# A change to a kernel

A Trainium2 kernel in Tile. Each change is traced through the code before it is run; then its result is given, and at the end why.

## The inputs

From the reference program:

~~~python
D_MODEL = 1024
BATCH = 1
SEQ = 256
DEPTH = 2
GRID_W = 64
CTX_LEN = 256
EPS = 1e-6
GLA_HEADS = 4
GLA_DK = 64
GLA_DV = 128
GLA_GATE_RANK = 16
GLA_GATE_NORM = 16.0
GLA_CHUNK = 64
MLA_HEADS = 4
MLA_NOPE = 128
MLA_ROPE = 64
MLA_V = 128
MLA_Q_RANK = 256
MLA_KV_RANK = 128
MLA_SCALE = (MLA_NOPE + MLA_ROPE) ** -0.5
ROPE_BASE = 10000.0
Q_BLOCK = 128
GLA_QK_W = GLA_HEADS * GLA_DK
GLA_V_W = GLA_HEADS * GLA_DV
MLA_V_W = MLA_HEADS * MLA_V
D_MIX = GLA_V_W + MLA_V_W
IN_PARTS = (('gla_q', GLA_QK_W), ('gla_k', GLA_QK_W), ('gla_v', GLA_V_W),
            ('gla_gf', GLA_GATE_RANK), ('gla_gb', GLA_GATE_RANK), ('gla_r', GLA_V_W),
            ('mla_cq', MLA_Q_RANK), ('mla_ckv', MLA_KV_RANK), ('mla_kr', MLA_ROPE))
D_IN = sum(w for _, w in IN_PARTS)
ALL_PARTS = tuple(n for n, _ in IN_PARTS)
CTX_STATE_PARTS = ('gla_k', 'gla_v', 'gla_gf', 'gla_gb', 'mla_ckv', 'mla_kr')
D_FF_DENSE = 2816
N_EXPERTS = 8
TOP_K = 2
D_FF_EXPERT = 3584
N_MOE = DEPTH // 2
def setup_inputs(seed: int = 0) -> dict:
    key = jax.random.key(seed)
    ks = iter(jax.random.split(key, 32))
    nrm = lambda shape, scale: jax.random.normal(next(ks), shape, jnp.float32) * scale
    gain = lambda shape: 1.0 + 0.02 * jax.random.normal(next(ks), shape, jnp.float32)
    D = D_MODEL
    return {
        'x': nrm((BATCH, SEQ, D), 1.0),
        'c': nrm((BATCH, D), 1.0),
        'ctx': nrm((BATCH, CTX_LEN, D), 1.0),
        'c_ctx': nrm((D,), 1.0),
        'w_mod': nrm((DEPTH, D, 6 * D), 0.5 * D ** -0.5),
        'b_mod': nrm((DEPTH, 6 * D), 0.02),
        'ln1_g': gain((DEPTH, D)),
        'ln2_g': gain((DEPTH, D)),
        'w_in': nrm((DEPTH, D, D_IN), D ** -0.5),
        'w_gla_g2': nrm((DEPTH, 2, GLA_GATE_RANK, GLA_QK_W), GLA_GATE_RANK ** -0.5),
        'b_gla_g2': nrm((DEPTH, 2, GLA_QK_W), 0.1),
        'gla_norm_g': gain((DEPTH, GLA_DV)),
        'mla_q_norm_g': gain((DEPTH, MLA_Q_RANK)),
        'w_uq': nrm((DEPTH, MLA_Q_RANK, MLA_HEADS * (MLA_NOPE + MLA_ROPE)), MLA_Q_RANK ** -0.5),
        'mla_kv_norm_g': gain((DEPTH, MLA_KV_RANK)),
        'w_ukv': nrm((DEPTH, MLA_KV_RANK, MLA_HEADS * (MLA_NOPE + MLA_V)), MLA_KV_RANK ** -0.5),
        'w_out': nrm((DEPTH, D_MIX, D), D_MIX ** -0.5),
        'ffn_w_gate': nrm((N_DENSE, D, D_FF_DENSE), D ** -0.5),
        'ffn_w_up': nrm((N_DENSE, D, D_FF_DENSE), D ** -0.5),
        'ffn_w_down': nrm((N_DENSE, D_FF_DENSE, D), D_FF_DENSE ** -0.5),
        'router_w': nrm((N_MOE, D, N_EXPERTS), D ** -0.5),
        'exp_w_gate': nrm((N_MOE, N_EXPERTS, D, D_FF_EXPERT), D ** -0.5),
        'exp_w_up': nrm((N_MOE, N_EXPERTS, D, D_FF_EXPERT), D ** -0.5),
        'exp_w_down': nrm((N_MOE, N_EXPERTS, D_FF_EXPERT, D), D_FF_EXPERT ** -0.5),
        'final_norm_g': gain((D,)),
    }
def setup_inputs(seed=0):
    import zlib
    import numpy as np
    out = dict(_drawn_inputs(seed))
    spreads = {}
    factors = {'ln1_g': 4.993,
     'ln2_g': 4.263,
     'b_gla_g2': 4.007,
     'gla_norm_g': 6.498,
     'mla_q_norm_g': 8.0,
     'mla_kv_norm_g': 8.0,
     'final_norm_g': 2.855}
    for name, (base, spread) in spreads.items():
        noise = np.random.default_rng([zlib.crc32(name.encode()), seed]).standard_normal(out[name].shape)
        drawn = base * np.exp(spread * noise) if base else spread * noise
        out[name] = jnp.asarray(drawn.astype(out[name].dtype))
    for name, factor in factors.items():
        out[name] = (out[name] * factor).astype(out[name].dtype)
    return out
~~~

## The kernel

This version passes the check below. Parts that the changes do not touch are left out, as marked.

~~~python
from contextlib import ExitStack
import numpy as np
import concourse.bass as bass
import concourse.tile as tile
from concourse import mybir
from concourse._compat import with_exitstack
F32 = mybir.dt.float32
F32R = mybir.dt.float32r
U8 = mybir.dt.uint8
U32 = mybir.dt.uint32
I32 = mybir.dt.int32
AF = mybir.ActivationFunctionType
ALU = mybir.AluOpType
AX = mybir.AxisListType
PSUM = bass.MemoryType.PSUM
P = 128
KD = 8
EPS = 1e-6
BS = [64, 32, 16, 8, 4, 2, 1]
NLEV = len(BS)
SCALE = 192.0 ** -0.5
FT0 = 22
PARTS = [(0, 8), (8, 8), (16, 6)]
NE = 8
NCH = 7
LOGEXP = "natural_log_exp_and_others"
(C_O32, C_ID, C_BC, C_ONE, C_S32, C_M256, C_M128, C_PERM, C_DUP, C_DUPS, C_COS, C_SIN, C_END) = (
    0, 32, 160, 672, 800, 832, 864, 896, 1024, 1152, 1280, 1536, 1792)
M_TRI, M_IOTA, M_FOLD, M_SLOT, M_TURN, M_END = 0, 128, 488, 496, 500, 508
NS, MORE = 96, 1
V_BM, V_LN1, V_LN2, V_FIN, V_GLA, V_QN, V_KVN, V_C, V_END = 0, 96, 112, 128, 136, 138, 142, 144, 160
G_TM, G_KM, G_MK, G_END = 0, 1920, 2176, 2560
Q_W, K_W, E_W = 64 * NLEV, 64 * (NLEV - 1), 960
@with_exitstack
def backbone(ctx: ExitStack, tc: tile.TileContext, io, out, dbg=None, upto="all"):
    nc = tc.nc
    dbg = dbg or {}
    def dump(name, ap):
        if name in dbg:
            nc.sync.dma_start(dbg[name], ap)
    def pool(stack, name, bufs=1, **kw):
        return stack.enter_context(tc.tile_pool(name=name, bufs=bufs, reuse_waits="tile", **kw))
# ... lines 43 to 47 left out
    def bank(name, tag="pj"):
        return ps.tile([P, 512], F32, tag=tag, name=name, bufs=2)
    def log_exp_set():
        tc.keep_in_program_order(nc.scalar.preload_act_table_set(LOGEXP))
    log_exp_set()
    vec = cst.tile([P, V_END], F32, name="vec")
    nc.sync.dma_start(vec, io["vecs"])
    cf = cst.tile([P, C_END], F32, name="cf")
    nc.sync.dma_start(cf[:, :C_ID], io["cst"][:, :C_ID])
    ident = cf[:, C_ID:C_ID + P]
    one = cst.tile([P, 1], F32, name="one")
    nc.vector.memset(one, 1.0)
    eps = cst.tile([P, 1], F32, name="eps")
    nc.vector.memset(eps, EPS)
    def x_tile(name):
        return xp.tile([P, KD, 512], F32, tag="x", name=name)
    modT = [cst.tile([P, 48, 2], F32, name=f"modT{i}") for i in range(2)]
    nc.gpsimd.memset(modT[1], 0.0)
    lnneg = cst.tile([P, 40], F32, name="lnneg")
    nc.vector.tensor_scalar(lnneg, vec[:, V_LN1:V_GLA], -0.5, None, op0=ALU.mult)
    gneg = cst.tile([P, 8], F32, name="gneg")
    nc.vector.tensor_scalar(gneg, vec[:, V_GLA:V_C], -0.5, None, op0=ALU.mult)
    cs = cst.tile([P, KD, 38], F32, name="cs")
    nc.gpsimd.memset(cs, 0.0)
    sg = cst.tile([P, 16], F32, name="sg")
    def log_sigmoid(o, x):
        nc.scalar.activation(o, x, AF.Abs)
        nc.scalar.activation(o, o, AF.Exp, scale=-1.0)
        nc.scalar.activation(o, o, AF.Ln, bias=one)
        nc.vector.scalar_tensor_tensor(o, x, 0.0, o, op0=ALU.min, op1=ALU.subtract)
# ... lines 78 to 81 left out
    def mm3(o, ah, al, bh, bl, first, last):
        nc.tensor.matmul(o, ah, bh, start=first, stop=False)
        nc.tensor.matmul(o, ah, bl, start=False, stop=False)
        pe_last[:] = [nc.tensor.matmul(o, al, bh, start=False, stop=last).ins]
    def split(src, hi, lo, eng=None):
        nc.scalar.activation(hi, src, AF.Copy)
        (eng or nc.vector).tensor_sub(lo, src, hi.bitcast(F32))
    def rstd_of(ms, n, tp, tag, preload=False):
        ln = tp.tile([P, n], F32, tag="n1", name=f"ln_{tag}", bufs=1)
# ... lines 91 to 95 left out
        y = tp.tile([P, n], F32, tag="n2", name=f"y_{tag}", bufs=1)
        moe_in["exp"] = nc.scalar.activation(y, ln, AF.Exp, scale=-0.5).ins
        a = tp.tile([P, n], F32, tag="n1", name=f"a_{tag}", bufs=1)
        nc.vector.scalar_tensor_tensor(a, ms, EPS, y, op0=ALU.add, op1=ALU.mult)
        nc.vector.tensor_mul(a, a, y)
        r = tp.tile([P, n], F32, tag="n3", name=f"r_{tag}", bufs=1)
        nc.vector.scalar_tensor_tensor(r, a, -3.0, y, op0=ALU.add, op1=ALU.mult)
        return r
    def token_sums(sq, nt, n, col, tag):
        q = n // 4
        st_ = bank(f"st_{tag}", "t0")[:, :q]
        for k in range(nt):
            s = sq(k)
            for j in range(4):
                nc.tensor.matmul(st_[32 * j:32 * j + 32], cf[:, col:col + 32], s[:, q * j:q * j + q],
                                 start=k == 0, stop=k == nt - 1)
        return st_
    def token_rs(st_, tp, tag, preload=False):
        q = st_.shape[1]
        rq = rstd_of(st_, q, tp, tag, preload)
        bc = bank(f"ms_{tag}", "t0")[:, :4 * q]
        for j in range(4):
            nc.tensor.matmul(bc[:, q * j:q * j + q], cf[:, C_BC + P * j:C_BC + P * j + P], rq, start=True, stop=True)
        return bc
    def x_sums(xT, tag, sq):
        def square(k):
            s = sq(k)
            if k % 2:
                nc.scalar.activation(s, xT[:, k], AF.Square)
            else:
                nc.vector.tensor_mul(s, xT[:, k], xT[:, k])
            return s
        return token_sums(square, KD, 512, C_O32, tag)
    def x_rs(st_, r, tp, tag, preload=False):
        nc.scalar.activation(r, token_rs(st_, tp, tag, preload), AF.Copy)
        return r
    def scales(layer, which, later=False):
        a = cst.tile([P, 8, 2], F32, tag="A", name=f"A{layer}{which}", bufs=2)
# ... lines 134 to 136 left out
        def fill_in(h):
            nc.vector.scalar_tensor_tensor(a[:, h], m[:, o + 8 + h.start:o + 8 + h.stop, :], 1.0,
                                           ln[:, h, None].to_broadcast([P, 4, 2]), op0=ALU.add, op1=ALU.mult)
# ... lines 140 to 144 left out
    def hl_tiles(name):
        hi = [hm.tile([P, 4, 512], F32R, tag="hi", name=f"{name}hi{i}", bufs=2) for i in range(2)]
        lo = [hm.tile([P, 4, 512], F32R, tag="lo", name=f"{name}lo{i}", bufs=2) for i in range(2)]
        def at(tiles):
            get = lambda k: tiles[k // 4][:, k % 4]
            get.whole = tiles
            return get
        return at(hi), at(lo)
    def modulated(xT, n, rs, a, b, hi, lo, tp, tag, ks=range(KD)):
        for k in ks:
            f = tp.tile([P, 512], F32, tag="f", name=f"f_{tag}{k}", bufs=5)
# ... lines 156 to 172 left out
    glc = pool(pre, "glc")
    stream = pool(pre, "stream")
    def raw_tile(shape, name):
        return stream.tile(shape, F32, tag="raw", name=name, bufs=2)
    def w_split(src, n, name, eng=None, shape=None):
        hi = stream.tile([P, KD, P], F32R, tag="whi", name=f"{name}h", bufs=2)[:, :n]
        lo = stream.tile([P, KD, P], F32R, tag="wlo", name=f"{name}l", bufs=2)[:, :n]
        if shape:
            hi, lo = (v.rearrange("p (j k) c -> p j k c", **shape) for v in (hi, lo))
        split(src, hi, lo, eng)
        return hi, lo
    def mod_turn(m, chunks):
        layer, c = chunks[0]
        pm = stream.tile([P, 512], F32, tag="pm", name=f"pm{layer}_{c}", bufs=1)
        nc.scalar.activation(pm, m, AF.Copy)
        for s in range(4):
            pe_last[:] = [nc.tensor.transpose(m[:, s * P:(s + 1) * P], pm[:, s * P:(s + 1) * P], ident).ins]
        n = 2 * len(chunks)
        red = stream.tile([P, 4, 8], F32, tag="red", name=f"red{layer}_{c}", bufs=1)[:, :, :n]
        nc.vector.tensor_reduce(red, m.rearrange("p (s j r) -> p s r j", s=4, j=4)[:, :, :n, :], axis=AX.X, op=ALU.add)
        for i, (layer, c) in enumerate(chunks):
# ... lines 194 to 196 left out
    def mod_group(chunks, src=None, tag="pj"):
        m = bank(f"mod{chunks[0][0]}_{chunks[0][1]}", tag)
        big = src is not None
        for i, (layer, c) in enumerate(chunks):
            at = 6 - 2 * i
            for h in range(2 if big else 4):
                n = 4 if big else 2
                raw = (src or stream).tile([P, n, 512], F32, tag="rm", name=f"rm{layer}_{c}_{h}", bufs=None if big else 2)
                w = io["w_mod"][layer, c]
                if big:
                    nc.sync.dma_start(raw.rearrange("p (h j) f -> p h j f", h=2),
# ... lines 208 to 210 left out
                for j in range(n):
                    k = n * h + j
                    g = k % 4
                    ins = nc.tensor.matmul(m[32 * g:32 * g + 32, :], cs[:, k, at:at + 32], raw[:, j, :],
                                           start=i == 0 and k < 4, stop=i == len(chunks) - 1 and k >= 4)
            pe_last[:] = [ins.ins]
            yield
        mod_turn(m, chunks)
        yield
    def mod_sums(groups, src, tp):
        for items in groups:
            sums = {}
            for layer, c in dict.fromkeys(i[:2] for i in items):
                vs = [v for l_, c_, v in items if (l_, c_) == (layer, c)]
                for h in range(2):
                    raw = src.tile([P, 4, 512], F32, tag="rm", name=f"rm{layer}_{c}_{h}", bufs=None)
                    nc.sync.dma_start(raw.rearrange("p (h j) f -> p h j f", h=2),
                                      io["w_mod"][layer, c, 2 * h:2 * h + 2].rearrange("h p j f -> p h j f"))
                    for j in range(4):
                        k = 4 * h + j
                        for v in vs:
                            by = cs[:, k, 6 + v:7 + v]
                            if k == 0:
                                sums[layer, c, v] = tp.tile([P, 512], F32, tag="msum", name=f"ms{layer}_{c}_{v}", bufs=4)
                            o = sums[layer, c, v]
                            if k == 0:
                                nc.vector.tensor_scalar(o, raw[:, j, :], by, None, op0=ALU.mult)
                            else:
                                nc.vector.scalar_tensor_tensor(o, raw[:, j, :], by, o, op0=ALU.mult, op1=ALU.add)
                        yield
            layer, c, _ = items[0]
            m = bank(f"mod{layer}_{c}")
            for g, i in enumerate(items):
                nc.tensor.matmul(m[32 * g:32 * g + 32, :], cf[:, C_ONE:C_ONE + 32], sums[i], start=True, stop=True)
            pm = stream.tile([P, 512], F32, tag="pm", name=f"pm{layer}_{c}", bufs=1)
            nc.scalar.activation(pm, m, AF.Copy)
            for s in range(4):
                nc.tensor.transpose(m[:, s * P:(s + 1) * P], pm[:, s * P:(s + 1) * P], ident)
            turned = m.rearrange("p (s g r) -> p g s r", s=4, g=4)
            for g, (layer, c, v) in enumerate(items):
                b = V_BM + 48 * layer + 4 * c
                nc.vector.tensor_add(modT[layer][:, 4 * c:4 * c + 4, v], turned[:, g, :, 0], vec[:, b:b + 4])
            yield
    def mod_chunks(layer, groups, src=None):
        for g in groups:
            yield from mod_group([(layer, c) for c in g], src)
    def drain(steps):
        for _ in steps:
            pass
    xT = x_tile("x0")
    for h in range(2):
        nc.sync.dma_start(xT[:, 4 * h:4 * h + 4], io["xT"][:, 4 * h:4 * h + 4])
    nc.sync.dma_start(cf[:, C_ID:C_ONE], io["cst"][:, C_ID:C_ONE])
    rs0 = glc.tile([P, 512], F32, tag="tmr", name="rs0", bufs=1)
    boot = ExitStack()
    start = boot.enter_context(tc.tile_pool(name="start", bufs=6, side=SIDE_R, reuse_waits="tile"))
    x_rs(x_sums(xT, "l0", lambda k: start.tile([P, 512], F32, tag="sq", name=f"sq0{k}", bufs=2)), rs0, start, "l0")
    drain(mod_group([(0, 0), (0, 2)], start, "t2"))
    w_first = []
    def load_first(i):
        w_first.append(raw_tile([P, 2, KD, P], f"rw0_{2 * i}"))
        nc.sync.dma_start(w_first[i], io["w_in"][0, i].rearrange("p (j k c) -> p j k c", j=2, c=P))
    load_first(0)
    tmr = glc.tile([P, 2, E_W], F32R, tag="tmr", name="tmr", bufs=1)
    kmr = glc.tile([P, 2, P], F32R, name="kmr")
    mask = glc.tile([P, 6, 64], U8, name="mask")
    def gla_constants(tp):
        raw = tp.tile([P, G_KM], F32, tag="gcr", name="gcr", bufs=1)
        nc.sync.dma_start(raw, io["gcst"][:, G_TM:G_KM])
        nc.gpsimd.tensor_copy(tmr.rearrange("p a b -> p (a b)"), raw)
        raw = tp.tile([P, G_KM], F32, tag="gcr", name="gcr2", bufs=1)[:, :G_END - G_KM]
        nc.sync.dma_start(raw, io["gcst"][:, G_KM:])
        nc.gpsimd.tensor_copy(kmr.rearrange("p a b -> p (a b)"), raw[:, :G_MK - G_KM])
        nc.gpsimd.tensor_copy(mask.rearrange("p a b -> p (a b)"), raw[:, G_MK - G_KM:])
    def layer_mix(layer, xT, x_src, fill, end, begun=None):
        ctx_on = layer == 0
        NQ = 512 if ctx_on else 256
        with ExitStack() as ll:
# ... lines 289 to 291 left out
            w2 = act.tile([P, 512], F32, tag="w2", name="w2", bufs=1)
            nc.sync.dma_start(w2[64:97], io["w2"][:, layer])
            kc = act.tile([P, 512], F32, tag="kc", name="kc", bufs=1)
            cq = act.tile([P, 2, 512], F32, name="cq")
            ckv = act.tile([P, 512], F32, name="ckv")
# ... lines 297 to 299 left out
            def proj_first():
                oo = [bank(f"pj0_{t}", ("pj", "t1")[t // 2]) for t in range(4)]
                def cut(p_, i):
                    hi, lo = w_split(w_first[p_][:, :, 4 * i:4 * i + 4], KD, f"w0_{p_}{i}", shape=dict(j=2))
                    return [(hi[:, j], lo[:, j]) for j in range(2)]
                def part(w, ts_, i, js):
                    for j in js:
                        k = 4 * i + j
                        for t in ts_:
                            hi, lo = w[t % 2 if len(w) == 2 else t]
                            mm3(oo[t], hi[:, j, :], lo[:, j, :], hhi(k), hlo(k), k == 0, k == KD - 1)
                def ordered(f, *args):
                    with tc.issue_after(pe_last[0]):
                        f(*args)
# ... lines 314 to 331 left out
                def rest():
                    part(w, range(4), 1, range(4))
                    yield from oo
# ... lines 335 to 384 left out
            o = next(first) if first else proj(0, 512)
            nc.scalar.activation(kc[0:96, :], o[0:96, :], AF.Copy)
            for t in range(1, 5):
                which = (t - 1) // 2
                n = 512 if which == 0 else NQ
                o = next(first) if first and t < 4 else proj(t, n)
                sc = 0.125 if which else 1.0
                if t % 2:
                    nc.scalar.activation(kq[:, which, 0, :n], o, AF.Copy, scale=sc)
                else:
                    nc.vector.tensor_scalar(kq[:, which, 1, :n], o, sc, None, op0=ALU.mult)
            if layer == 0:
                nc.sync.dma_start(cf[:, C_ONE:], io["cst"][:, C_ONE:])
                with tc.tile_pool(name="gcr", bufs=1, reuse_waits="tile") as gcr:
                    gla_constants(gcr)
# ... lines 400 to 405 left out
            with ExitStack() as gl:
                g1p = pool(gl, f"gla{layer}")
                *gates, cross = gla_states(layer, g1p, tmp, kq, vt, kc, w2)
                go = g1p.tile([P, 4, NQ], F32, name=f"go{layer}")
                def latents(i):
                    o = proj(9 + i if i else 5, NQ if i else 512)
                    if i:
                        nc.scalar.activation(cq[:, i - 1, :NQ], o, AF.Copy)
                    else:
                        nc.scalar.activation(ckv, o, AF.Copy)
                        norm_kv()
                    if i == 2:
                        norm_q()
                def sq_of(src, n, tag):
                    s = tmp.tile([P, n], F32, tag="sq", name=f"sq_{tag}", bufs=2)
                    nc.scalar.activation(s, src, AF.Square)
                    return s
                def norm_kv():
                    st_ = token_sums(lambda k: sq_of(ckv, 512, f"ck{layer}"), 1, 512, C_M128, f"ck{layer}")
                    r = token_rs(st_, tmp, f"ck{layer}")
                    nc.vector.scalar_tensor_tensor(ckv, ckv, gneg[:, 6 + layer:7 + layer], r, op0=ALU.mult, op1=ALU.mult)
                def norm_q():
                    st_ = token_sums(lambda k: sq_of(cq[:, k, :NQ], NQ, f"cq{layer}{k}"), 2, NQ, C_M256, f"cq{layer}")
                    r = token_rs(st_, tmp, f"cq{layer}")
                    for k in range(2):
                        g = gneg[:, 2 + 2 * layer + k:3 + 2 * layer + k]
                        nc.vector.scalar_tensor_tensor(cq[:, k, :NQ], cq[:, k, :NQ], g, r, op0=ALU.mult, op1=ALU.mult)
                def out_gate(h):
                    o = proj(12 + h, NQ)
                    s = tmp.tile([P, NQ], F32, tag="f", name=f"sr{layer}_{h}", bufs=2)
                    log_sigmoid(s, o)
                    nc.scalar.activation(s, s, AF.Exp)
                    nc.vector.tensor_mul(go[:, h, :], o, s)
                work = [lambda i=i: latents(i) for i in range(3)] + [lambda h=h: out_gate(h) for h in range(4)]
                ts_ = (2, 3, 0, 1) if ctx_on else (0, 1)
                late, prep = [], None
                for n, t in enumerate(ts_):
                    late.append(gla_tile(layer, t, g1p, tmp, kq, vt, *gates, cross))
                    for w in (work[4 * n:4 * n + 4] if ctx_on else work[7 * n:7 * n + 7]):
                        w()
                        next(fill, None)
                        next(fill, None)
                    if n == 1:
                        mhi, mlo = hl_tiles(f"m{layer}")
                    if n == len(ts_) - 2:
                        prep = mla_queries(layer, NQ, g1p, tmp, act, kc, cq)
                    while n and late:
                        late.pop(0)(go, mhi, mlo)
                drain(fill)
                xT = x_tile(f"xr{layer}")
                nc.sync.dma_start(xT[:, :, :NQ], x_src)
# ... lines 457 to 463 left out
            for t in range(KD):
                w_t = io["w_out"][layer, t // 2]
                if t < 2:
                    raw = stream.tile([P, 1, KD, P], F32, tag="rm", name=f"ro{layer}_{t}", bufs=2)
                    nc.sync.dma_start(raw, w_t[:, t:t + 1])
                elif t % 2 == 0:
# ... lines 470 to 473 left out
                    elif t == 4:
                        raw = glc.tile([P, 2, KD, P], F32, tag="tmr", name=f"ro{layer}_{t}", bufs=1)
# ... lines 476 to 494 left out
    def mla_queries(layer, NQ, m1, tmp, act, kc, cq):
        wuq = raw_tile([P, 2, 768], f"wuq{layer}")
        nc.sync.dma_start(wuq, io["w_uq"][layer])
        wukv = raw_tile([P, 2, 4, P], f"wukv{layer}")
        nc.sync.dma_start(wukv, io["w_ukv"][layer])
        cosT, sinT = cf[:, C_COS:C_COS + 256], cf[:, C_SIN:C_SIN + 256]
        def rope(dst, sw, tag):
            t = tmp.tile([P, 512], F32, tag="f", name=f"rp{layer}{tag}", bufs=2)[:, :256]
            nc.vector.tensor_mul(t, sw, sinT)
            nc.vector.tensor_mul(dst, dst, cosT)
            nc.vector.tensor_add(dst, dst, t)
        def whole(name):
            return tmp.tile([P, 512], F32, tag="f", name=f"{name}{layer}", bufs=2)
# ... lines 508 to 528 left out
        def queries(h):
            qn = m1.tile([P, 512], F32, tag="eq", name=f"qn{h}", bufs=2)[:, :NQ]
            o = bank(f"qn{layer}_{h}")[:, :NQ]
            for k in range(2):
                nc.tensor.matmul(o, wuq[:, k, 128 * h:128 * h + 128], cq[:, k, :NQ], start=k == 0, stop=k == 1)
            nc.scalar.activation(qn, o, AF.Copy)
            qa = m1.tile([P, 2, 512], F32R, tag="kz", name=f"qa{h}", bufs=2)[:, :, :NQ]
            o = bank(f"qa{layer}_{h}")[:, :NQ]
            nc.tensor.matmul(o, wukv[:, 0, h], qn, start=True, stop=True)
            split(o, qa[:, 0], qa[:, 1])
            return qa[:, 0], qa[:, 1]
        return kr, qr, queries, wukv
    def hi_lo(tp, hi_tag, lo_tag, n, name, lo_tp=None):
        return tuple(p_.tile([P, 512], F32R, tag=g, name=f"{name}_{g}", bufs=1)[:, :n]
                     for p_, g in ((tp, hi_tag), (lo_tp or tp, lo_tag)))
    def mla(layer, NQ, m1, tmp, ckv, mhi, mlo, kr, qr, queries, wukv):
# ... lines 545 to 554 left out
        for h in range(4):
# ... lines 556 to 559 left out
            u = tmp.tile([P, 512], F32, tag="sq", name=f"u{layer}_{h}", bufs=2)[:, :NQ]
            for grp in range(2 if ctx_on else 1):
                k0 = 0 if grp == 0 else 2
                nk = 4 - k0
                pth = m1.tile([P, 4, 256], F32R, tag="ek", name=f"pth{layer}_{h}{grp}", bufs=2)
                ptl = m1.tile([P, 4, 256], F32R, tag="qz", name=f"ptl{layer}_{h}{grp}", bufs=2)
                for qi in range(2):
# ... lines 567 to 572 left out
                    mx = tmp.tile([P, 4], F32, tag="mx", name=f"mx{layer}_{h}{q}", bufs=3)
                    nc.vector.reduce_max(mx[:, 0:1], s, axis=AX.X)
                    nc.vector.tensor_scalar(mx[:, 1:2], mx[:, 0:1], -SCALE, None, op0=ALU.mult)
                    pr = tmp.tile([P, 512], F32, tag="f", name=f"pr{layer}_{h}{q}", bufs=2)[:, :nk * P]
# ... lines 577 to 592 left out
    def gla_states(layer, g1, tmp, kq, vt, kc, w2):
        ctx_on = layer == 0
        ghi, glo = {}, {}
        for t in (2, 3, 0, 1):
            ghi[t] = g1.tile([P, 512], F32R, tag=f"gh{t}", name=f"ghi{t}", bufs=1)
            glo[t] = g1.tile([P, 512], F32R, tag=f"gl{t}", name=f"glo{t}", bufs=1)
        pst = g1.tile([P, 4, 2, 2, P], F32, name="pst")
        dps = bank(f"dps{layer}", "t2")
        for t in (2, 3, 0, 1):
# ... lines 602 to 604 left out
            a = tmp.tile([P, 512], F32, tag="sq", name=f"ga{layer}_{t}", bufs=2)
# ... lines 606 to 614 left out
            kt = tmp.tile([P, 512], F32, tag="f", name=f"kt{layer}_{t}", bufs=2)
# ... lines 616 to 630 left out
        dsum = tmp.tile([P, 512], F32, tag="sq", name=f"ds{layer}", bufs=2)
# ... lines 632 to 635 left out
        dec = g1.tile([P, 4, 4], F32, name="dec")
        nc.scalar.activation(dec, dtr.rearrange("p (c t r) -> p c t r", c=4, t=4)[:, :, :, 0], AF.Exp)
        S = {(3, 0): pst[:, 2, :, 0], (2, 1): pst[:, 3, :, 1]}
        for d, t, frm in ((0, 0, 3), (1, 1, 2), (0, 1, 0), (1, 0, 1)):
            src = S[frm, d]
            S[t, d] = dst = g1.tile([P, 2, P], F32, name=f"S{t}{d}")
# ... lines 642 to 644 left out
        cross = [g1.tile([P, P], F32, name=f"cross{hh}") for hh in range(2)]
# ... lines 646 to 648 left out
    def gla_tile(layer, t, g1, tmp, kq, vt, S, ghi, glo, cross):
        ts_ = slice(t * P, t * P + P)
        o = bank(f"o{layer}_{t}", "t2")
        ss = g1.tile([P, 4], F32, tag="ss", name=f"ss{layer}_{t}", bufs=2)
        for p_ in range(2):
            tag = f"{layer}_{t}{p_}"
            q, k = kq[:, 1, p_, ts_], kq[:, 0, p_, ts_]
            eq = g1.tile([P, 2, Q_W], F32, tag="eq", name=f"eq{tag}", bufs=2)
            ek = g1.tile([P, 2, 512], F32, tag="ek", name=f"ek{tag}", bufs=2)
            qz = g1.tile([P, 8, P], F32, tag="qz", name=f"qz{tag}", bufs=2)
            kz = g1.tile([P, 8, P], F32, tag="kz", name=f"kz{tag}", bufs=2)
# ... lines 660 to 676 left out
            for hh in range(2):
# ... lines 678 to 686 left out
                at = g1.tile([P, 64], F32, tag="at", name=f"at{tag}{hh}", bufs=4)
# ... lines 688 to 701 left out
                junk = tmp.tile([P, P], F32, tag="jk", name=f"jk{tag}{hh}", bufs=1)
                nc.scalar.activation(junk, oo, AF.Square, scale=128.0 ** -0.5, accum_out=ss[:, h:h + 1])
        rs = rstd_of(ss, 4, g1, f"o{layer}_{t}")
        on = tmp.tile([P, 512], F32, tag="sq", name=f"on{layer}_{t}", bufs=2)
        nc.vector.tensor_mul(on.rearrange("p (h v) -> p h v", h=4), o.rearrange("p (h v) -> p h v", h=4),
                             rs[:, :, None].to_broadcast([P, 4, P]))
        def done(go, mhi, mlo):
            tr = bank(f"tr{layer}_{t}", "t2")
            for h in range(4):
                nc.tensor.transpose(tr[:, h * P:h * P + P], on[:, h * P:h * P + P], ident)
            g = go[:, :, ts_]
            nc.vector.scalar_tensor_tensor(g, tr.rearrange("p (h t) -> p h t", h=4), gneg[:, layer:layer + 1], g,
                                           op0=ALU.mult, op1=ALU.mult)
            split(g, mhi.whole[0][:, :, ts_], mlo.whole[0][:, :, ts_], nc.gpsimd)
        return done
    def ffn(xT):
        with ExitStack() as ll:
            fm = ll.enter_context(tc.tile_pool(name="fm", bufs=4, reuse_waits="tile"))
            a2, sh2, g2 = scales(0, 1)
            hhi, hlo = hl_tiles("f")
            with ExitStack() as nl:
                md = pool(nl, "mdf", side=SIDE_R)
                st_ = x_sums(xT, "f", lambda k: md.tile([P, 512], F32, tag="sq", name=f"sqf{k}", bufs=8))
                rs = x_rs(st_, md.tile([P, 512], F32, name="rsf"), md, "f")
# ... lines 726 to 730 left out
            def step(n):
                for _ in range(n):
                    next(steps, None)
            for k0, nk in PARTS:
                ghi = fp.tile([P, KD, 512], F32R, tag="ghi", name=f"ghi{k0}")
                glo = fp.tile([P, KD, 512], F32R, tag="glo", name=f"glo{k0}")
                for t in range(nk):
# ... lines 738 to 747 left out
                    s = tmp.tile([P, 512], F32, tag="f", name=f"sg{k0 + t}", bufs=2)
# ... lines 749 to 764 left out
            sq = [hm.tile([P, 4, 512], F32, tag="lo", name=f"sq1{i}", bufs=2) for i in range(2)]
            log_exp_set()
            rs = x_rs(x_sums(xT, "l1", lambda k: sq[k // 4][:, k % 4]), glc.tile([P, 512], F32, name="rs1"), tmp, "l1")
# ... lines 768 to 770 left out
    def open_moe():
# ... lines 772 to 774 left out
        mraw.extend((raws.enter_context(tc.tile_pool(name="mraw", bufs=8, side=SIDE_R, reuse_waits="tile")), raws))
        x = tok.tile([P, 2, 1024], F32, name="xtok")
        mc = tok.tile([P, M_END], F32, name="mc")
        nc.sync.dma_start(mc, io["mcst"])
        wr = tok.tile([P, KD, 32], F32, name="wr")
        nc.sync.dma_start(wr, io["w_r"])
        wsh = tok.tile([P, KD, NE], F32, name="wsh")
        nc.vector.tensor_mul(wsh, wr[:, :, :NE], sh2[:, :, 0:1].to_broadcast([P, KD, NE]))
        csum = tok.tile([P, NE], F32, name="csum")
# ... lines 784 to 787 left out
        lconst = tok.tile([P, NE], F32, name="lconst")
        nc.vector.tensor_copy(lconst, lc[:, :NE])
        lg = bank("lg", "t2")
        ss = tok.tile([P, 2, 5], F32, name="ss")
        moe_in.update(x=x, mc=mc, lg=lg, lconst=lconst, ss=ss, a2=a2, sh2=sh2, g2=g2)
        tb = {}
        def squares(part, src):
            junk = bank(f"junk{part}", "t2").rearrange("p (t c) -> p t c", t=2)
            for t in range(2):
                nc.scalar.activation(junk[:, t, :src.shape[2]], src[:, t], AF.Square, scale=1.0 / 32,
                                     accum_out=ss[:, t, part:part + 1])
# ... lines 799 to 818 left out
    def moe(xT):
        mr = mraw[0]
        with ExitStack() as ll:
# ... lines 822 to 825 left out
            def token_rstd(i, s, tag, **kw):
                ms = tmp.tile([P, 2], F32, tag="ms", name=f"ms_{tag}", bufs=2)[:, :i]
                nc.vector.tensor_reduce(ms, s, axis=AX.X, op=ALU.add)
                return rstd_of(ms, i, tmp, tag, **kw)
            rs = token_rstd(2, ss, "m")
            rooted = moe_in["exp"]
            lgq = mp.tile([P, 256], F32, name="lgq")
# ... lines 833 to 836 left out
            g2row, g2rest = (mp.tile([P, 512 // (1 + i)], F32, name=f"g2row{i}") for i in range(2))
# ... lines 838 to 846 left out
            lgs = mp.tile([P, 2, 8], F32, name="lgs")
# ... lines 848 to 851 left out
            tx = xp.tile([P, 2, 2, 1024], F32R, tag="x", name="tx")
# ... lines 853 to 855 left out
            mx = mp.tile([P, 2, 8], F32, name="mx")
            ix = mp.tile([P, 2, 8], U32, name="ix")
# ... lines 858 to 860 left out
            fx = mp.tile([P, 2, 2], F32, name="fx")
            nc.vector.tensor_copy(fx, ix[:, :, 0:2])
            oh = mp.tile([P, 2, 2, 8], F32, name="oh")
            nc.vector.tensor_tensor(oh, mc[:, None, None, M_IOTA:M_IOTA + 8].to_broadcast([P, 2, 2, 8]),
                                    fx[:, :, :, None].to_broadcast([P, 2, 2, 8]), op=ALU.is_equal)
            msel = mp.tile([P, 2, 8], F32, name="msel")
# ... lines 867 to 874 left out
            pos = mp.tile([P, 2, 8], F32, name="pos")
# ... lines 876 to 879 left out
            key = mp.tile([P, NE], F32, name="key")
            tally = mp.tile([P, NE], F32, name="tally")
            nc.vector.tensor_copy(tally, count)
            nc.vector.scalar_tensor_tensor(key, count, float(NE), names, op0=ALU.mult, op1=ALU.subtract)
            grid = mp.tile([P, 3, NE, NE], F32, name="grid")
# ... lines 885 to 887 left out
            rank = mp.tile([P, NE], F32, name="rank")
# ... lines 889 to 891 left out
            def in_turn(name, src, dt=F32):
                nc.vector.tensor_tensor(part, turn_of, src[:, None, :].to_broadcast([P, NE, NE]), op=ALU.mult)
                o = mp.tile([P, NE], F32, name=f"{name}f")
                nc.vector.tensor_reduce(o, part, axis=AX.X, op=ALU.add)
                if dt != F32:
                    i = mp.tile([P, NE], dt, name=name)
                    nc.vector.tensor_copy(i, o)
                    return i
                return o
# ... lines 901 to 916 left out
            def load(src, name, home=None):
                if home is None:
                    home = free[rot[0] % len(free)]
                    rot[0] += 1
                tp, tag, bufs = home
                raw = tp.tile([P, 2048], F32, tag=tag, name=name, bufs=bufs)
                n, e, at = src
                nc.sync.dma_start(raw, io[n][bass.ds(which[e], 1), at].rearrange("o p c -> p (o c)"))
                return raw
            def zeroed(shape, name, tp, dt=F32, **kw):
                z = tp.tile(shape, dt, name=name, **kw)
                (nc.vector if tp is ps else nc.gpsimd).memset(z.bitcast(F32), 0.0)
                return z
            G, U = (bank(n) for n in "GU")
            T, Tt = (bank(n, "t0") for n in ("T", "Tt"))
            Y, Y3 = (bank(n, "t1") for n in ("Y", "Y3"))
            back = zp.tile([P, 4, 256], F32R, name="back")
            yf = zeroed([P, 2, 512], "yf", zp)
            yhi, ylo = (zp.tile([P, 2, 512], F32R, name=n) for n in ("yhi", "ylo"))
            def select(e):
                sel = xsp.tile([P, 2, 2, NS], F32R, tag="sel", name=f"sel{e}", bufs=2)
                for i in range(2):
                    for t in range(2):
                        nc.vector.tensor_scalar(sel[:, t, i, :], iota, at_turn[t][:, e + i:e + i + 1], None, op0=ALU.is_equal)
                return sel
            def gather_pair(e, xs):
                sel = select(e)
                for k in range(KD):
                    o = bank(f"gx{e}_{k}", "t2")[:, :2 * NS]
                    for i, src in enumerate((thi, tlo)):
                        for t in range(2):
                            nc.tensor.matmul(o, src[:, t, k * P:k * P + P], sel[:, t].rearrange("p i s -> p (i s)"),
                                             start=i + t == 0, stop=i + t == 2)
                    nc.scalar.activation(xs[:, k].rearrange("p i s -> p (i s)"), o, AF.Identity, bias=sh2[:, k, 0:1],
                                         scale=a2[:, k, 0:1])
            def tokens_of(e):
                return xsp.tile([P, KD, 2, NS], F32, tag="xs", name=f"xs{e}", bufs=2)
            wts = mp.tile([P, 4, 2], F32, name="wts")
            comb = mp.tile([P, 2, 8], F32, name="comb")
            def weigh():
                nc.vector.tensor_sub(wts[:, 0], mx[:, :, 1], mx[:, :, 0])
                nc.scalar.activation(wts[:, 0], wts[:, 0], AF.Exp)
                nc.vector.tensor_scalar(wts[:, 1], wts[:, 0], 1.0, None, op0=ALU.add)
                nc.vector.reciprocal(wts[:, 2], wts[:, 1])
                nc.vector.tensor_mul(wts[:, 3], wts[:, 0], wts[:, 2])
                for t in range(2):
                    nc.vector.tensor_scalar(comb[:, t, :], oh[:, t, 0, :], wts[:, 2, t:t + 1], None, op0=ALU.mult)
                    nc.vector.scalar_tensor_tensor(comb[:, t, :], oh[:, t, 1, :], wts[:, 3, t:t + 1], comb[:, t, :],
                                                   op0=ALU.mult, op1=ALU.add)
            def weights_of(e, at, homes=(None, None)):
                return [load((n, e, at), f"{n}{e}_{at}", h) for n, h in zip(("w_eg", "w_eu"), homes)]
# ... lines 968 to 971 left out
            cmax = mp.tile([P, 1], F32, name="cmax")
            counts = in_turn("counts", tally)
            nc.vector.reduce_max(cmax, counts, axis=AX.X)
            cint = mp.tile([P, 1], I32, name="cint")
            nc.vector.tensor_copy(cint, cmax)
            over = mp.tile([P, NE], F32, name="over")
            nc.vector.tensor_scalar(over, counts, 64.5, None, op0=ALU.is_gt)
            oint = mp.tile([P, NE], I32, name="oint")
# ... lines 980 to 983 left out
            where = zp.tile([P, NE, 256], F32, name="where")
            def lay_out():
                for e in range(0, NE, 2):
                    o = bank(f"where{e}", "t2")
                    for i in range(4):
                        col = at_turn[i % 2][:, e + i // 2:e + i // 2 + 1]
                        nc.tensor.matmul(o[:, i * P:i * P + P], col.to_broadcast([P, P]), ident, start=True, stop=True)
                    nc.scalar.activation(where[:, e:e + 2].rearrange("p e t -> p (e t)"), o, AF.Copy)
            def send_back(e):
                for q in range(4):
                    nc.vector.tensor_scalar(back[:, q], where[:, e], mc[:, M_SLOT + q:M_SLOT + q + 1], None,
                                            op0=ALU.is_equal)
            def outcome(big):
                for dh in range(2):
                    rows, rest = slice(64 * dh, 64 * dh + 64), slice(64 - 64 * dh, 128 - 64 * dh)
                    nc.vector.tensor_mul(yf[rows, dh], Y[rows], g2row[rows])
                    if big:
                        for v in range(2):
                            r = slice(rest.start + 32 * v, rest.start + 32 * v + 32)
                            nc.vector.tensor_mul(yf[r, dh, 256 * v:256 * v + 256], Y3[r, :256], g2rest[r])
                    else:
                        nc.gpsimd.memset(yf[rest, dh], 0.0)
                split(yf, yhi, ylo)
            def scatter(e):
                for dh in range(2):
                    for t in range(2):
                        o = bank(f"sc{e}_{dh}{t}", "t2")
                        for q in range(2):
                            w = slice(256 * q, 256 * q + 256)
                            for n, v in enumerate((yhi, ylo)):
                                nc.tensor.matmul(o[:, w], back[:, 2 * dh + q, t * P:t * P + P], v[:, dh, w],
                                                 start=n == 0, stop=n == 1)
                        w = slice(512 * dh, 512 * dh + 512)
                        nc.vector.scalar_tensor_tensor(x[:, t, w], o, comb_turn[t][:, e:e + 1], x[:, t, w],
                                                       op0=ALU.mult, op1=ALU.add)
            def width(p):
                return 512 if p < 3 else 256
# ... lines 1021 to 1039 left out
            def gated(e, p, big):
                N = width(p)
                s = mp.tile([P, 512], F32, tag="s", name=f"s{e}{p}{big}", bufs=2)[:, :N]
                tc.keep_in_program_order(nc.scalar.activation(s, G[:, :N], AF.Silu))
                nc.vector.tensor_mul(s, U[:, :N], s)
                s3 = None
                if big:
                    s3 = mp.tile([P, 512], F32, tag="s3", name=f"s3{e}{p}", bufs=2)[:, :N]
                    nc.scalar.activation(s3, T[:, :N], AF.Copy)
                return s, s3
            def turn(e, p, hid, big):
                N = width(p)
# ... lines 1052 to 1055 left out
                ht = mp.tile([P, 512], F32, tag="ht", name=f"ht{e}{p}{big}", bufs=2)[:, :N]
                nc.scalar.activation(ht, tr, AF.Copy)
                h3 = None
                if big:
# ... lines 1060 to 1062 left out
                    h3 = mp.tile([P, 4, 2, 32], F32, tag="h3", name=f"h3{e}{p}", bufs=2)[:, :N // P]
                    sg3 = mp.tile([P, 4, 2, 32], F32, tag="sg3", name=f"sg3{e}{p}", bufs=1)[:, :N // P]
# ... lines 1065 to 1110 left out
            def soon(e):
                return tc.switch_hint({mybir.EngineType.PE: large[e]}, 2, f"size{e}")
            def run_main():
# ... lines 1114 to 1116 left out
                for e in range(1, NE):
                    xs = nxt or xs
                    raws = weights_of(e, 0, homes[:2])
                    first, done = gate_up(e, 0, xs, 0, raws, True, False, 64)
# ... lines 1121 to 1124 left out
                    nxt = tokens_of(e + 1) if e % 2 and e + 1 < NE else None
                    at = rot[0] % len(free)
                    for arm in tc.Switch(large[e], 2, hint):
                        rot[0] = at
# ... lines 1129 to 1134 left out
            lnrow = hm.tile([P, 1024], F32, tag="hi", name="lnrow", bufs=2)
            nc.sync.dma_start(lnrow, io["ln_row"])
            many = nc.values_load(cint[0:1, 0:1], min_val=0, max_val=256)
            for lo_, hi_ in ((NS, NS + P), (NS + P, 256)):
                with tc.If(many > lo_):
                    overflow(tc, nc, lo_, dict(locals(), ps_bank=bank, mm3=mm3, split=split, io=io))
                    log_exp_set()
            fs = mp.tile([P, 2, 2], F32, name="fs")
            for n in range(2):
                for t in range(2):
                    junk = mp.tile([P, 512], F32, tag="sg", name=f"junk{n}{t}", bufs=2)
                    nc.scalar.activation(junk, x[:, t, 512 * n:512 * n + 512], AF.Square, scale=1.0 / 32,
                                         accum_out=fs[:, t, n:n + 1])
            res = hm.tile([P, 2, 1024], F32, tag="lo", name="res", bufs=2)
# ... lines 1149 to 1151 left out
            for t in range(2):
                for n in range(2):
                    v = res[:, t, 512 * n:512 * n + 512]
                    if n:
                        nc.scalar.activation(v, v, AF.Copy, scale=rs[:, t:t + 1])
                    else:
                        nc.vector.tensor_scalar(v, v, rs[:, t:t + 1], None, op0=ALU.mult)
                nc.sync.dma_start(out[:, t], res[:, t])
    xT = layer_mix(0, xT, io["xT"], mod_chunks(0, ((4, 5), (6, 7), (8, 9))), lambda: None)
# ... lines 1161 to 1168 left out
    spill = dram.tile([P, KD, 256], F32, name="spill")
    nc.sync.dma_start(spill, xT[:, :, :256])
    xT = layer_mix(1, xT, spill, iter(()), open_moe, begun)
    if xT is None:
        pre.close()
# ... lines 1174 to 1177 left out
def overflow(tc, nc, first, v):
    mc, pos, comb, x, thi, tlo, io, mr = (v[n] for n in ("mc", "pos", "comb", "x", "thi", "tlo", "io", "mr"))
    a2, sh2, g2, ident, ones, bank, mm3, split = (
        v[n] for n in ("a2", "sh2", "g2", "ident", "ones", "ps_bank", "mm3", "split"))
    one_up = M_IOTA + 1 + first
    with tc.tile_pool(name=f"ov{first}", bufs=1, reuse_waits="tile") as op, tc.For_i(0, NE, 1) as ev:
        pc = op.tile([P, 4], F32, name="pc")
# ... lines 1185 to 1187 left out
        sel = op.tile([P, 2, P], F32R, name="ovsel")
        sel_t = op.tile([P, 256], F32R, name="ovselT")
        w_slot = op.tile([P, 1], F32, name="ovw")
        o = bank("s2t", "t2")
        for t in range(2):
            nc.vector.tensor_scalar(sel[:, t, :], mc[:, one_up:one_up + P], pc[:, t:t + 1], None, op0=ALU.is_equal)
            nc.tensor.transpose(o[:, t * P:t * P + P], sel[:, t, :].bitcast(F32), ident)
        for t in range(2):
            nc.tensor.matmul(o[:, 256:257], sel[:, t, :].bitcast(F32), pc[:, 2 + t:3 + t], start=t == 0, stop=t == 1)
        nc.scalar.activation(sel_t, o[:, :256], AF.Copy)
        nc.vector.tensor_copy(w_slot, o[:, 256:257])
        xhi = op.tile([P, KD, P], F32R, name="ovxhi")
        xlo = op.tile([P, KD, P], F32R, name="ovxlo")
        for k in range(KD):
# ... lines 1202 to 1205 left out
            f = op.tile([P, 512], F32, tag="sg", name=f"ovgf{k}", bufs=2)[:, :P]
# ... lines 1207 to 1209 left out
        def cut(src, name):
            hi = op.tile([P, 1024], F32R, tag="ehi", name=f"{name}h", bufs=2)
            lo = op.tile([P, 1024], F32R, tag="elo", name=f"{name}l", bufs=2)
            split(src, *(w.rearrange("p (k c) -> p k c", c=src.shape[2]) for w in (hi, lo)))
            return hi, lo
        def weights(n, at, width=None):
            src = io[n][bass.ds(ev, 1), at].rearrange("o p c -> p (o c)")
            if width is None:
                return src
            return src.rearrange("p (k h f) -> p k h f", k=2, h=2)[:, :, width]
        y = [bank(f"ovy{n}") for n in range(2)]
        for c in range(NCH):
            oo = []
            for i, n in enumerate(("w_eg", "w_eu")):
                o = bank(f"oveg{c}{i}", f"t{i}")
                for half in range(2):
                    raw = op.tile([P, 4, 512], F32, tag="raw", name=f"ovr{c}{i}{half}", bufs=3)
# ... lines 1227 to 1238 left out
            s = op.tile([P, 512], F32, tag="sg", name=f"ovs{c}", bufs=2)
# ... lines 1240 to 1244 left out
            hh = op.tile([P, 512], F32R, tag="hh", name=f"ovhh{c}", bufs=2)
            hl = op.tile([P, 512], F32R, tag="hl", name=f"ovhl{c}", bufs=2)
            split(tr, hh, hl)
            for half in range(2):
                raw = op.tile([P, 2, 1024], F32, tag="raw", name=f"ovd{c}{half}", bufs=3)
# ... lines 1250 to 1257 left out
        g2row = op.tile([P, 2, 512], F32, name="ovg2")
        for n in range(2):
            o = bank(f"ovg{n}", "t2")
            for q in range(4):
                dg = op.tile([P, P], F32, tag="dg", name=f"ovdg{n}{q}", bufs=2)
# ... lines 1263 to 1265 left out
        for n in range(2):
            f = op.tile([P, 512], F32, tag="sg", name=f"ovyf{n}", bufs=2)
            nc.vector.scalar_tensor_tensor(f, y[n], w_slot, g2row[:, n], op0=ALU.mult, op1=ALU.mult)
            yh = op.tile([P, 512], F32R, tag="hh", name=f"ovyh{n}", bufs=2)
            yl = op.tile([P, 512], F32R, tag="hl", name=f"ovyl{n}", bufs=2)
# ... lines 1271 to 1277 left out
SIDE_R = "right"
def constants():
# ... lines 1280 to 1325 left out
    return {"cst": c, "mcst": np.ascontiguousarray(m.astype(f)), "gcst": np.ascontiguousarray(g.astype(f))}
def layout(x, c, ctx, c_ctx, w_mod, b_mod, ln1_g, ln2_g, w_in, w_gla_g2, b_gla_g2, gla_norm_g,
           mla_q_norm_g, w_uq, mla_kv_norm_g, w_ukv, w_out, ffn_w_gate, ffn_w_up, ffn_w_down,
           router_w, exp_w_gate, exp_w_up, exp_w_down, final_norm_g):
# ... lines 1330 to 1332 left out
    rows = [b_mod.reshape(96, P), ln1_g.reshape(16, P), ln2_g.reshape(16, P), final_norm_g.reshape(8, P),
            gla_norm_g.reshape(2, P), mla_q_norm_g.reshape(4, P), mla_kv_norm_g.reshape(2, P),
            c.reshape(8, P), c_ctx.reshape(8, P)]
# ... lines 1336 to 1369 left out
def build(arrays, dbg_shapes=None, upto="all"):
    import concourse.bacc as _bacc
    nc = _bacc.Bacc("TRN2", target_bir_lowering=False, num_devices=1)
    io = {n: nc.dram_tensor(f"in_{n}", v.shape, mybir.dt.from_np(v.dtype), kind="ExternalInput").ap()
          for n, v in arrays.items()}
    out = nc.dram_tensor("out_0", (P, 2, 1024), F32, kind="ExternalOutput").ap()
    dbg = {n: nc.dram_tensor(f"dbg_{n}", s, F32, kind="ExternalOutput").ap() for n, s in (dbg_shapes or {}).items()}
    with tile.TileContext(nc) as tc:
        backbone(tc, io, out, dbg, upto)
    return nc
def kernel(**inputs):
    from concourse.bass_utils import run_bass_kernel_spmd as _run
    arrays = layout(**{k: np.asarray(v) for k, v in inputs.items()})
    nc = build(arrays)
    r = _run(nc, [{f"in_{n}": v for n, v in arrays.items()}], core_ids=[0])
    o = r.results[0]["out_0"]
    return np.ascontiguousarray(o.transpose(1, 0, 2).reshape(1, 256, 1024))
~~~

## The check

Each version is built for the chip and then run in the instruction-level simulator with its race detector on. The run must end, and the outputs must be finite and agree with the reference within bounds. A version can fail by a data race, a semaphore race, a deadlock, NaN or inf, wrong values, a read of memory that it has not written, or a refusal by the build. The simulator fills memory that was never written with NaN and refuses most reads of bytes that still belong to an earlier tile. Tile gives a tile its slot at its first write; tiles of one tag take their slots in the order in which the code first writes them, while other ready work may be reordered; a deadlock over slots is found when the kernel is built.

## Change 1, to the kernel above

~~~diff
--- before.py
+++ after.py
@@ -222,16 +222,20 @@
             sums = {}
             for layer, c in dict.fromkeys(i[:2] for i in items):
                 vs = [v for l_, c_, v in items if (l_, c_) == (layer, c)]
-                for h in range(2):
-                    raw = src.tile([P, 4, 512], F32, tag="rm", name=f"rm{layer}_{c}_{h}", bufs=None)
-                    nc.sync.dma_start(raw.rearrange("p (h j) f -> p h j f", h=2),
-                                      io["w_mod"][layer, c, 2 * h:2 * h + 2].rearrange("h p j f -> p h j f"))
-                    for j in range(4):
-                        k = 4 * h + j
+                for h in range(2 if src else 4):
+                    n = 4 if src else 2
+                    raw = (src or stream).tile([P, n, 512], F32, tag="rm", name=f"rm{layer}_{c}_{h}", bufs=None if src else 2)
+                    if src:
+                        nc.sync.dma_start(raw.rearrange("p (h j) f -> p h j f", h=2),
+                                          io["w_mod"][layer, c, 2 * h:2 * h + 2].rearrange("h p j f -> p h j f"))
+                    else:
+                        nc.sync.dma_start(raw, io["w_mod"][layer, c, h])
+                    for j in range(n):
+                        k = n * h + j
                         for v in vs:
                             by = cs[:, k, 6 + v:7 + v]
                             if k == 0:
-                                sums[layer, c, v] = tp.tile([P, 512], F32, tag="msum", name=f"ms{layer}_{c}_{v}", bufs=4)
+                                sums[layer, c, v] = tp.tile([P, 512], F32, tag="msum", name=f"ms{layer}_{c}_{v}", bufs=len(items))
                             o = sums[layer, c, v]
                             if k == 0:
                                 nc.vector.tensor_scalar(o, raw[:, j, :], by, None, op0=ALU.mult)
@@ -243,9 +247,10 @@
             for g, i in enumerate(items):
                 nc.tensor.matmul(m[32 * g:32 * g + 32, :], cf[:, C_ONE:C_ONE + 32], sums[i], start=True, stop=True)
             pm = stream.tile([P, 512], F32, tag="pm", name=f"pm{layer}_{c}", bufs=1)
-            nc.scalar.activation(pm, m, AF.Copy)
+            rows = 32 * len(items)
+            nc.scalar.activation(pm[:rows], m[:rows], AF.Copy)
             for s in range(4):
-                nc.tensor.transpose(m[:, s * P:(s + 1) * P], pm[:, s * P:(s + 1) * P], ident)
+                nc.tensor.transpose(m[:, s * P:s * P + rows], pm[:rows, s * P:(s + 1) * P], ident[:rows, :rows])
             turned = m.rearrange("p (s g r) -> p g s r", s=4, g=4)
             for g, (layer, c, v) in enumerate(items):
                 b = V_BM + 48 * layer + 4 * c
@@ -443,8 +448,8 @@
                     late.append(gla_tile(layer, t, g1p, tmp, kq, vt, *gates, cross))
                     for w in (work[4 * n:4 * n + 4] if ctx_on else work[7 * n:7 * n + 7]):
                         w()
-                        next(fill, None)
-                        next(fill, None)
+                        for _ in range(8):
+                            next(fill, None)
                     if n == 1:
                         mhi, mlo = hl_tiles(f"m{layer}")
                     if n == len(ts_) - 2:
@@ -1157,7 +1162,8 @@
                     else:
                         nc.vector.tensor_scalar(v, v, rs[:, t:t + 1], None, op0=ALU.mult)
                 nc.sync.dma_start(out[:, t], res[:, t])
-    xT = layer_mix(0, xT, io["xT"], mod_chunks(0, ((4, 5), (6, 7), (8, 9))), lambda: None)
+    fill = mod_sums([[(0, c, v) for v in range(2)] for c in range(4, 10)], None, stream)
+    xT = layer_mix(0, xT, io["xT"], fill, lambda: None)
     if xT is None:
         pre.close()
         return
~~~

### Trace

1. The hunks in order.
- Hunk 1 (`mod_sums` loads): with `src` None, the weights come in four `[P, 2, 512]` tiles from pool `stream`, tag "rm", `bufs=2`, loaded from `io["w_mod"][layer, c, h]`, with `k = n * h + j`. The tag "msum" gets `bufs=len(items)` instead of 4.
- Hunk 2 (`mod_sums` tail): the copy `m`→`pm` and the four transposes are cut to `rows = 32 * len(items)`. This touches bank `m` (tag "pj"), `pm` (tag "pm", one slot) and `ident`.
- Hunk 3 (`layer_mix`): 8 `next(fill, None)` per work item instead of 2.
- Hunk 4: layer 0's fill becomes `mod_sums` with six groups, chunks 4 to 9, two items each, `src=None`, `tp=stream`.

2. Load indices. `io["w_mod"][layer, c, 2 * h:2 * h + 2].rearrange("h p j f -> p h j f")` fills a `[P, 4, 512]` tile viewed with `h=2`, so one `[layer, c, h]` entry is `[P, 2, 512]` and h runs 0 to 3. The new load matches the tile shape. Trips: h=0 gives k=0,1; h=2 gives k=4,5; h=3 gives k=6,7. The big path gives k=4h+j with source index 2h+j//2, which is the same pairing: k=5 is entry 2, row 1 in both.

3. Tag "rm" in `stream`. Each raw tile is read by four VectorE operations (2 j × 2 v) that are all traced before the tile two turns later is written. The `w_out` tiles `ro{layer}_{t}` under the same tag with `bufs=2` are `[P, 1, 8, 128]`, 4096 bytes, equal to `[P, 2, 512]`. They are written after `drain(fill)`. The two-slot rotation holds no cycle.

4. Tag "msum". `sums[0, c, 0]` and `sums[0, c, 1]` are both first written at k=0 by `tensor_scalar`, accumulated in place through k=7, and read by the two matmuls. Two live tiles fill the two slots. Group c+1 writes at its k=0 after group c's matmuls in code order. Those matmuls need a "pj" slot, and the earlier holders of that tag are freed by work traced earlier. The other call of `mod_sums` lies in lines left out; the passing `bufs=4` and full-bank copy there need four items per group, so `len(items)` is 4 and `rows` is 128.

5. Operands. `by = cs[:, k, 6 + v:7 + v]` is an fp32 `[P, 1]` scalar in SBUF. `mod_group` places chunk i at `at = 6 - 2 * i`, so for i=0 columns 6 and 7 of `cs` become output rows 0 and 1, the two values of v. `cf[:, C_ONE:C_ONE + 32]` is loaded by `nc.sync.dma_start(cf[:, C_ONE:], ...)` under `if layer == 0`, which precedes the first `next(fill, None)` in the trace. `ident` is loaded by `cf[:, C_ID:C_ONE]` at the start.

6. What is written in `m`. With two items, g=0 writes `m[0:32, :]` and g=1 writes `m[32:64, :]`, 512 columns each, `start=True`. The Trainium skill, page "PSUM — Partial Sum Buffer", states that a first matmul clears the written-bits only in the quadrants it writes, so g=1 leaves g=0 alone. Does the copy read partitions never written? `nc.scalar.activation(pm[:rows], m[:rows], AF.Copy)` with rows=64 reads only partitions 0 to 63. That slice closes the question.

7. Transposes. The input `pm[:64, s*128:(s+1)*128]` is `[64, 128]`, the identity is `[64, 64]`, both starting at partition 0, and the output `m[:, s*128:s*128+64]` is `[128, 64]` fp32. For s=0 the columns are 0 to 63; for s=3 they are 384 to 447. Partitions 64 to 127 of `m` receive their first write here. The transposes overwrite what the copy read, and they depend on `pm`, which the copy writes, so they follow it. Do they add onto the matmul results in partitions 0 to 63, where the bits are set? `nc.tensor.transpose` takes no start flag in this code. The four-item path and `mod_turn` transpose onto the same bank after matmuls set its bits, and their results are right only if the transpose overwrites; the narrower output does not change the instruction's flags.

8. The read of `turned`. `m.rearrange("p (s g r) -> p g s r", s=4, g=4)` gives r=32, and `turned[:, g, :, 0]` addresses column 128s+32g. For g=0 that is 0, 128, 256, 384; for g=1 it is 32, 160, 288, 416. All lie inside the 64 columns written per s, on all 128 partitions. Columns 64 to 127 of each block, unwritten on partitions 64 to 127, belong to g=2,3, and `enumerate(items)` stops at g=1. The value at partition p, column 128s+32g, is `pm[32g, 128s+p]`, the partition sum of `sums[i]` at feature 128s+p of chunk c. It is added to `vec[:, b:b + 4]` with b = 4c, 16 to 39 for layer 0. The add has one PSUM input and one SBUF input, which VectorE allows.

9. Coverage and timing of `modT[0]`. The old fill wrote chunks 4 to 9; the new one writes `modT[0][:, 16:40, v]` for v=0,1, the same range. Each group yields 8+1=9 times, 54 in all. In layer 0, `work[0:4]` and `work[4:8]` hold 4+3=7 items, 56 steps, so the generator ends inside n=1. The old fill had 3 groups of 3 yields and ended after the fifth item. Is there a reader of columns 16 to 39 between the fifth and seventh item? The printed `out_gate`, `gla_tile` and `latents` lines read no `modT`; `proj`, `scales` and part of `gla_tile` are left out. The gate and the second shift and scale belong to the output projection and `ffn`, both after `drain(fill)`. In layer 1 the fill is `iter(())`, so the loop does nothing.

10. Slots of "pj" and "pm". The bank `m` is allocated, written and last read between two yields, so it is never held across a work item, whereas `mod_group` held it over yields. `pm` has one slot and its readers, the transposes, come directly after its write. ScalarE and VectorE accesses to `m` are separated by the transposes through data dependence.

11. Space. `stream` gains "msum", 2 × 512 × 4 = 4096 bytes per partition, for as long as `pre` is open, which spans both layers and `ffn`. "rm" and "pm" already exist in that pool. The total cannot be formed, since pool definitions and many tiles are in lines left out. The kernel reuses tags heavily across phases, a sign of little room, so a refusal for space stays open.

12. Weighing. No printed line shows a race, a slot cycle or a wrong index. The riskiest new access is `turned[:, g, :, 0]` on a partly written bank, closed by `m[:, s * P:s * P + rows]` covering columns 128s and 128s+32 on all partitions. The remaining risk is the 4096 extra bytes of SBUF, which the printed lines do not show to overflow. The forecast is a pass, with a build refusal for space as the next most likely result.

Verdict before the run: it passes the check (chance of passing: 66 in 100).

### Result

The version passed the check.

## Why change 1 passed

A near version read memory that it had not written, or went out of bounds:

~~~text
RuntimeError: Attempt to read data for psum tensor mod0_4_1104 (id: 49) accessed memory that's potentially conflicting with
  - pj0_5_998 (line 49, id: 45)
~~~

From that version to this one:

~~~diff
--- before.py
+++ after.py
@@ -248,7 +248,8 @@
                 nc.tensor.matmul(m[32 * g:32 * g + 32, :], cf[:, C_ONE:C_ONE + 32], sums[i], start=True, stop=True)
             pm = stream.tile([P, 512], F32, tag="pm", name=f"pm{layer}_{c}", bufs=1)
-            nc.scalar.activation(pm, m, AF.Copy)
+            rows = 32 * len(items)
+            nc.scalar.activation(pm[:rows], m[:rows], AF.Copy)
             for s in range(4):
-                nc.tensor.transpose(m[:, s * P:(s + 1) * P], pm[:, s * P:(s + 1) * P], ident)
+                nc.tensor.transpose(m[:, s * P:s * P + rows], pm[:rows, s * P:(s + 1) * P], ident[:rows, :rows])
             turned = m.rearrange("p (s g r) -> p g s r", s=4, g=4)
             for g, (layer, c, v) in enumerate(items):
~~~

The weak place is the PSUM bank `m` in `mod_sums`. The new fill has two items per group, so the matmuls on `m[32 * g:32 * g + 32, :]` for g=0,1 write partitions 0 to 63 only. The near version kept `nc.scalar.activation(pm, m, AF.Copy)`, which reads all 128 partitions. The deciding rule comes from the check and the message: most reads of bytes that still belong to an earlier tile are refused, the full copy's among them. The message names `mod0_4`, the bank of chunk 4, the first group, against `pj0_5`, which by its name is an earlier projection bank; the bytes are likely partitions 64 to 127.

`rows = 32 * len(items)` is 64, so the copy reads `m[:rows]` only. The transposes write columns 128s to 128s+63 on all 128 partitions, and `turned[:, g, :, 0]` reads columns 128s and 128s+32, both inside that range.

The full copy also stands in the passing kernel. `mod_turn` makes one after `mod_group`, where `g = k % 4` writes all four quadrants; in `mod_sums` itself it needs four items per group, and that call is not printed.

On the chip (not run), the near version's stale rows would likely reach only columns that g=0,1 never read.

The trace in hindsight. Steps 6 and 8 decided it: "with rows=64 reads only partitions 0 to 63", and the read columns 0, 128, 256, 384 and 32, 160, 288, 416 lie inside what the transposes write.

Steps 4, 7, 9 and 11 rested on unprinted matter: the four items of the other `mod_sums` call, the flags of `transpose` inferred from `mod_turn`, the possible readers of `modT[0]` in `scales` and `proj`, and the SBUF total. The result settles these in the build and simulator: the 4096 bytes of "msum" fit, no slot cycle arose, and the values agree.

To carry over. When a routine that fills a PSUM bank 32 partitions per item is called with fewer than four items, list the partitions and columns actually written and check every later read of that bank, the evacuating copy first, against that list.
